# A change to a kernel

A Trainium2 kernel in raw Bass. Each change is traced through the code before it is run; then its result is given, and at the end why.

## The inputs

From the reference program:

~~~python
D_MODEL = 1024
BATCH = 1
SEQ = 256
DEPTH = 2
CHUNK = 64
N_A_LAYERS = DEPTH // 2
N_B_LAYERS = DEPTH - N_A_LAYERS
HEAD_DIM = 64
MIX_WIDTH = D_MODEL
MEM_HEADS = 4
MEM_WIDTH = MEM_HEADS * HEAD_DIM
MIXER_WIDTH = MIX_WIDTH - MEM_WIDTH
POOL_WINDOWS = (2, 4, 8, 16)
POOL_GROUPS = len(POOL_WINDOWS)
POOL_GROUP_WIDTH = MIXER_WIDTH // POOL_GROUPS
ATTN_HEADS = MIXER_WIDTH // HEAD_DIM
KV_HEADS = 4
GQA_GROUP = ATTN_HEADS // KV_HEADS
WINDOW = 128
WINDOW_CHUNKS = WINDOW // CHUNK
ROT_DIM = HEAD_DIM // 4
ROPE_THETA = 500000.0
D_FF = ((8 * D_MODEL // 3 + 127) // 128) * 128
N_MEM = 256
EPS = 1e-6
NEG_INF = -1e30
kernel_name = 'hybrid_pool_swa_sink_yoco_encoder'
_drawn_inputs = setup_inputs
def setup_inputs(seed: int = 0) -> dict:
    key = jax.random.key(seed)
    ks = jax.random.split(key, 26)
    def nrm(k, shape, fan_in):
        return jax.random.normal(k, shape, jnp.float32) * (fan_in ** -0.5)
    def gain(k, shape):
        return 1.0 + 0.05 * jax.random.normal(k, shape, jnp.float32)
    start = jax.random.randint(ks[2], (BATCH, 1), 0, 4096, dtype=jnp.int32) * CHUNK
    positions = (start + jnp.arange(SEQ, dtype=jnp.int32)[None, :]).astype(jnp.int32)
    return {
        'x': jax.random.normal(ks[0], (BATCH, SEQ, D_MODEL), jnp.float32),
        'mem': jax.random.normal(ks[1], (BATCH, N_MEM, D_MODEL), jnp.float32),
        'positions': positions,
        'ffn1_norm': gain(ks[3], (DEPTH, D_MODEL)),
        'ffn1_w_gate_up': nrm(ks[4], (DEPTH, D_MODEL, 2 * D_FF), D_MODEL),
        'ffn1_w_down': nrm(ks[5], (DEPTH, D_FF, D_MODEL), D_FF),
        'mix_norm': gain(ks[6], (DEPTH, D_MODEL)),
        'w_in': nrm(ks[7], (DEPTH, D_MODEL, MIX_WIDTH), D_MODEL),
        'w_out': nrm(ks[8], (DEPTH, MIX_WIDTH, D_MODEL), MIX_WIDTH),
        'pool_w': nrm(ks[9], (N_A_LAYERS, POOL_GROUPS, POOL_GROUP_WIDTH, POOL_GROUP_WIDTH), POOL_GROUP_WIDTH),
        'pool_scale': gain(ks[10], (N_A_LAYERS, MIXER_WIDTH)),
        'attn_q_norm': gain(ks[11], (N_B_LAYERS, HEAD_DIM)),
        'attn_sinks': 0.5 * jax.random.normal(ks[12], (N_B_LAYERS, ATTN_HEADS), jnp.float32),
        'kv_norm': gain(ks[13], (D_MODEL,)),
        'w_kv': nrm(ks[14], (D_MODEL, 2 * KV_HEADS * HEAD_DIM), D_MODEL),
        'k_norm': gain(ks[15], (HEAD_DIM,)),
        'mem_norm': gain(ks[16], (DEPTH, D_MODEL)),
        'w_mem_kv': nrm(ks[17], (DEPTH, D_MODEL, 2 * MEM_WIDTH), D_MODEL),
        'mem_q_norm': gain(ks[18], (DEPTH, HEAD_DIM)),
        'mem_k_norm': gain(ks[19], (DEPTH, HEAD_DIM)),
        'ffn2_norm': gain(ks[20], (DEPTH, D_MODEL)),
        'ffn2_w_gate_up': nrm(ks[21], (DEPTH, D_MODEL, 2 * D_FF), D_MODEL),
        'ffn2_w_down': nrm(ks[22], (DEPTH, D_FF, D_MODEL), D_FF),
    }
def setup_inputs(seed=0):
    import zlib
    import numpy as np
    out = dict(_drawn_inputs(seed))
    spreads = {}
    factors = {'attn_q_norm': 8.0,
     'attn_sinks': 8.0,
     'kv_norm': 7.912,
     'k_norm': 8.0,
     'mem_norm': 8.0,
     'mem_q_norm': 8.0,
     'mem_k_norm': 8.0}
    for name, (base, spread) in spreads.items():
        noise = np.random.default_rng([zlib.crc32(name.encode()), seed]).standard_normal(out[name].shape)
        drawn = base * np.exp(spread * noise) if base else spread * noise
        out[name] = __import__('jax').numpy.asarray(drawn.astype(out[name].dtype))
    for name, factor in factors.items():
        out[name] = (out[name] * factor).astype(out[name].dtype)
    return out
~~~

## The kernel

This version passes the check below. Parts that the changes do not touch are left out, as marked.

~~~python
from contextlib import ExitStack
import numpy as np
import concourse.bass as bass
from concourse import mybir
F32 = mybir.dt.float32
F32R = mybir.dt.float32r
I32 = mybir.dt.int32
ALU = mybir.AluOpType
ACT = mybir.ActivationFunctionType
AX = mybir.AxisListType
P = 128
D = 1024
S = 256
NT = S // P
KC = D // P
FF = ((8 * D // 3 + 127) // 128) * 128
FB = 256
STEPS = FF // FB
HD = 64
MIXER = 768
NHA = MIXER // HD
KVH = 4
GQA = NHA // KVH
MEMH = 4
GROUPS = 4
GW = MIXER // GROUPS
GC = GW // 2
WINDOWS = (2, 4, 8, 16)
CHUNK = 64
ROT = HD // 4
RH = ROT // 2
EPS = 1e-6
NEG_INF = -1e30
SM_SCALE = HD ** -0.5
SLOTS = 3
WARM_PRODUCTS = 13
MAGIC = 1.5 * 2.0 ** 23
SUM_BANK = 0
GU_BANK = 4
TR_BANK = 6
PT_BANK = 4
O_BANK = 6
def two_pi_parts():
    a = np.floor(2 * np.pi * 2 ** 9) / 2 ** 9
    b = np.floor((2 * np.pi - a) * 2 ** 22) / 2 ** 22
    return float(a), float(b), float(2 * np.pi - a - b)
FFN_UNITS = 3 * STEPS
UNIT = {}
# ... lines 49 to 51 left out
    UNIT[_name] = _u
    _u += _n
UNITS = _u
STAGES = list(UNIT)
NORMS = [("h", "main"), ("mem", "side"), ("h", "main"), ("h", "main"), ("h", "side"), ("h", "main"),
         ("mem", "side"), ("h", "main"), ("h", "main")]
SPLITS = ["N0", "N1", "N2", "Y0", "N3", "N4", "N5", "N6", "N7", "Y1", "N8"]
RESID_BEFORE = {0: 0, 2: 1, 3: 2, 4: 3, 5: 3, 7: 4, 8: 5}
HEADNORMS = ["mk0", "mq0", "k1", "mk1", "qa1", "qm1"]
HEADREADY = ["mk0", "k1", "mk1", "qa1", "qm1"]
HEADTS = [("mk0", 0, 6, 0), ("mq0", 0, 0, 1), ("k1", 0, 6, 2), ("mk1", 0, 4, 3),
          ("qa1", 0, 6, 4), ("qa1", 1, 4, 4), ("qm1", 1, 4, 5), ("qm1", 0, 6, 4)]
ROUNDS = [("mem", 0, 0, MEMH, 2 * P), ("mem", 1, 0, MEMH, 2 * P),
          ("band", 0, 0, 8, P), ("band", 1, 0, 8, P), ("band", 0, 8, 4, P), ("band", 1, 8, 4, P),
          ("mem", 0, 0, MEMH, 2 * P), ("mem", 1, 0, MEMH, 2 * P)]
LAYER_ROUNDS = [(0, 2), (2, 8)]
SMALL_LOADS = 18
SOFT = 1024
# ... lines 70 to 91 left out
def encoder_kernel(nc, a, out):
    with ExitStack() as ctx:
        def sb(name, shape, dt=F32):
            return ctx.enter_context(nc.sbuf_tensor(name, shape, dt))
        def sem(name):
            return ctx.enter_context(nc.semaphore(name))
        ps = ctx.enter_context(nc.psum_tensor("ps", [P, 8, 512], F32))
        w_raw = [sb(f"w_raw{s}", [P, 4, 512]) for s in range(SLOTS)]
        w_hi = [sb(f"w_hi{s}", [P, 4, 512], F32R) for s in range(SLOTS)]
        w_lo = [sb(f"w_lo{s}", [P, 4, 512], F32R) for s in range(SLOTS)]
# ... lines 102 to 104 left out
        tr_hi = {n: sb(f"{n}T_hi", [P, KC, S], F32R) for n in ("main", "side")}
        tr_lo = {n: sb(f"{n}T_lo", [P, KC, S], F32R) for n in ("main", "side")}
# ... lines 107 to 112 left out
        mkv_sb = sb("mkv_sb", [P, NT, 512])
# ... lines 114 to 159 left out
        lo_ready = [sem(f"lo_ready{s}") for s in range(SLOTS)]
        weights_used = [sem(f"weights_used{s}") for s in range(SLOTS)]
# ... lines 162 to 166 left out
        split_lo = sem("split_lo")
# ... lines 168 to 175 left out
        mkv_done = sem("mkv_done")
        mkv_ready = sem("mkv_ready")
# ... lines 178 to 186 left out
        head_ready = sem("head_ready")
# ... lines 188 to 205 left out
        out_landed = sem("out_landed")
        def slot(u):
            return u % SLOTS
        def cycle(u):
            return u // SLOTS
        def product_done(eng, t, first_done, count, u):
            if t == 0:
                eng.wait_ge(first_done, count)
            else:
                eng.wait_ge(weights_used[slot(u)], cycle(u) * 2 + 2)
        sum_units = [UNIT["ffn0"] + FFN_UNITS - 1, UNIT["out0"] + 3, UNIT["ffn1"] + FFN_UNITS - 1,
                     UNIT["ffn2"] + FFN_UNITS - 1, UNIT["out1"] + 3, UNIT["ffn3"] + FFN_UNITS - 1]
        def half(w, b):
            return w[:, 2 * b:2 * b + 2, :]
        def split_index(name, t, b):
            return (SPLITS.index(name) * NT + t) * 2 + b
        def head_view(name):
            src = {"mk": mkv_sb[:, :, 0:MEMH * HD], "k": kv_sb[:, :, 0:KVH * HD],
                   "mq": xn[:, :, MIXER:D], "qa": xn[:, :, 0:8 * HD], "qm": xn[:, :, 8 * HD:D]}[name[:-1]]
            return src.rearrange("p t (n d) -> p t n d", d=HD)
        def turn_bank(t, b):
            return SUM_BANK + 2 * t + b
        def score_view(r):
            kind, t, h0, nh, width = ROUNDS[r]
            flat = ps[:, 2 * (r % 2):2 * (r % 2) + 2, :].rearrange("p b n -> p (b n)")
            return flat[:, 0:nh * width].rearrange("p (n k) -> p n k", n=nh)
        def scale_view(r):
            kind, t, h0, nh, width = ROUNDS[r]
            if r < LAYER_ROUNDS[0][1]:
                return head_rs[:, HEADNORMS.index("mq0"), t * MEMH:(t + 1) * MEMH]
            if kind == "mem":
                return head_rs[:, HEADNORMS.index("qm1"), 8 * t + 4:8 * t + 8]
            return head_rs[:, HEADNORMS.index("qa1" if h0 == 0 else "qm1"), 8 * t:8 * t + nh]
        def probs_view(r):
            kind, t, h0, nh, width = ROUNDS[r]
            return probs[:, r % 2, 0:nh * width].rearrange("p (n k) -> p n k", n=nh)
        block = ctx.enter_context(nc.Block())
        @block.sync
        def _(sp):
# ... lines 245 to 250 left out
            def load(u, c, halves):
                if not isinstance(c, int) or c > 0:
                    sp.wait_ge(lo_ready[slot(u)], c * 2)
                for dst, src in halves:
                    sp.dma_start(dst, src).then_inc(raw_landed[slot(u)], 16)
            def load_gate_up(name, i):
                for j in range(2):
                    u = UNIT[name] + j
                    load(u, cycle(u) + i,
                         [(w_raw[slot(u)][:, :, g * FB:(g + 1) * FB],
                           w_gu[name][:, 4 * j:4 * j + 4, g, bass.ds(i * FB, FB)]) for g in range(2)])
            def load_down(name, i):
                u = UNIT[name] + 2
                load(u, cycle(u) + i,
                     [(half(w_raw[slot(u)], b).rearrange("p n d -> p (n d)"),
                       w_dn[name][:, bass.ds(i * 2 + b, 1), :].rearrange("p c d -> p (c d)")) for b in range(2)])
            def load_dense(name, m):
                w = dense[name].rearrange("(k p) n -> p k n", p=P)
                n, j = m // 2, m % 2
                u = UNIT[name] + m
                load(u, cycle(u), [(half(w_raw[slot(u)], b),
                                    w[:, 4 * j + 2 * b:4 * j + 2 * b + 2, n * 512:(n + 1) * 512]) for b in range(2)])
            def first_two(name):
                if name.startswith("ffn"):
                    load_gate_up(name, 0)
                else:
                    load_dense(name, 0)
                    load_dense(name, 1)
# ... lines 279 to 305 left out
        def _(pool):
            step = [0]
            def link(ins):
                step[0] += 1
                ins.then_inc(pool_step, 1)
                pool.wait_ge(pool_step, step[0])
            def load_gain(k):
                if k >= 2:
                    pool.wait_ge(xn_ready, (k - 2) * NT + NT)
                pool.dma_start(gain[:, k % 2, :], gains[k].partition_broadcast(P)).then_inc(gain_landed[k % 2], 16)
            def load_mem():
                pool.dma_start(ycat[:, :, :], a["mem"][0].rearrange("(t p) d -> p t d", p=P)).then_inc(mem_again_landed, 16)
            def row_roots(k):
                for t in range(NT):
                    c = (k % 2) * NT + t
                    pool.wait_ge(row_summed, k * NT + t + 1)
                    link(nc.gpsimd.tensor_scalar(row_ms[:, c:c + 1], row_ss[:, c:c + 1], 1.0 / D, EPS, ALU.mult, ALU.add))
                    nc.gpsimd.tensor_tensor(row_rs[:, c:c + 1], row_ms[:, c:c + 1], minus_half[:, 0:1],
                                            ALU.pow).then_inc(row_scaled, 1)
            def head_roots(name):
                x = HEADNORMS.index(name)
                n = head_view(name).shape[1] * head_view(name).shape[2]
                pool.wait_ge(head_summed, x + 1)
                share, eps = (1.0, EPS * HD) if name[0] == "q" or name[1] == "q" else (1.0 / HD, EPS)
                link(nc.gpsimd.tensor_scalar(head_ms[:, x, 0:n], head_ss[:, x, 0:n], share, eps, ALU.mult, ALU.add))
                nc.gpsimd.tensor_tensor(head_rs[:, x, 0:n], head_ms[:, x, 0:n], minus_half[:, 0:n],
                                        ALU.pow).then_inc(head_scaled, 1)
# ... lines 333 to 368 left out
            head_roots("mq0")
            pool.wait_ge(turned, split_index("Y0", 1, 1) + 1)
            load_mem()
            for k in (3, 4, 5, 6):
# ... lines 373 to 382 left out
        def _(act):
            def high(u, c, part=None):
                s = slot(u)
                act.wait_ge(raw_landed[s], (c + 1) * 32)
                for b in range(2) if part is None else (part,):
                    if not isinstance(c, int) or c > 0:
                        act.wait_ge(weights_used[s], c * 2 + (b - 1))
                    nc.scalar.copy(half(w_hi[s], b), half(w_raw[s], b)).then_inc(hi_ready[s], 1)
            def high_u(u):
                if u < UNITS:
                    high(u, cycle(u))
# ... lines 394 to 408 left out
            def split(name, t, dest):
                for b in range(2):
                    q = split_index(name, t, b)
                    act.wait_ge(turned, q + 1)
                    nc.scalar.copy(tr_hi[dest][:, 4 * b:4 * b + 4, t * P:(t + 1) * P],
                                   ps[:, turn_bank(t, b), :].rearrange("p (k t) -> p k t", k=4)).then_inc(split_hi, 1)
            def silu(c, t, u, used):
                if t == 0:
                    act.wait_ge(gu_done, c + 1)
                else:
                    act.wait_ge(weights_used[slot(u + 1)], used * 2 + 2)
                nc.scalar.activation(silu_g[:, t, :], ps[:, GU_BANK + t, 0:FB], ACT.Silu).then_inc(silu_ready, 1)
            def actT_high(e):
                act.wait_ge(act_turned, e + 1)
                nc.scalar.copy(actT_hi[:, :, :, :].rearrange("p c t n -> p (c t n)"),
                               ps[:, TR_BANK, :]).then_inc(actT_hi_ready, 1)
            def ffn(f, between=None):
                u = UNIT[f"ffn{f}"]
                c0 = f * STEPS
                e0 = f * (STEPS + 1)
                def step(c, first=False):
                    if not first:
                        high(u + 2, c - 1 + cycle(u + 2))
                    silu(c0 + c, 0, u, None)
                    if not first:
                        actT_high(e0 + c - 1)
                    high(u, c + 1 + cycle(u))
                    silu(c0 + c, 1, u, cycle(u + 1) + c)
                    high(u + 1, c + 1 + cycle(u + 1))
                step(0, first=True)
                if between is not None:
                    between()
                step(1)
                with act.Fori(2, STEPS - 1) as i:
                    step(i)
                last = STEPS - 1
                high(u + 2, last - 1 + cycle(u + 2))
                silu(c0 + last, 0, u, None)
                actT_high(e0 + last - 1)
                high_u(u + FFN_UNITS)
                silu(c0 + last, 1, u, cycle(u + 1) + last)
                high_u(u + FFN_UNITS + 1)
                for fc in range(2):
                    act.wait_ge(act_turned, e0 + last + fc + 1)
                    act.wait_ge(weights_used[slot(u + 2)], (last - 1 + cycle(u + 2)) * 2 + fc + 1)
                    nc.scalar.copy(actT_hi[:, fc, :, :].rearrange("p t n -> p (t n)"),
                                   ps[:, TR_BANK + fc, fc * FB:(fc + 1) * FB]).then_inc(actT_hi_ready, 1)
                    high(u + 2, last + cycle(u + 2), fc)
            def head_copy(y):
                name, part, bank, g = HEADTS[y]
                dst = {"mk0": mkT, "mk1": mkT, "k1": kT, "mq0": mqT, ("qm1", 1): mqT}.get(name if part == 0 else (name, part))
                first = 4 * part + (8 if name == "qm1" else 0)
                dst = qT[:, first:first + 4, :] if dst is None else dst[:, :, :]
                if y == 0:
                    act.wait_ge(consts_landed, 16 * SMALL_LOADS)
                    act.wait_ge(ones_ready, 3)
                act.wait_ge(head_turned, y + 1)
                nc.scalar.activation(dst.rearrange("p n t -> p (n t)"),
                                     ps[0:HD, bank:bank + 2, :].rearrange("p b n -> p (b n)"), ACT.Copy,
                                     scale=head_gain_col[:, g:g + 1]).then_inc(headT_ready, 1)
            def z_copy(l, n, t):
                product_done(act, t, z_done, l * 2 + n + 1, UNIT[f"z{l}"] + 2 * n + 1)
                nc.scalar.copy(xn[:, t, n * 512:(n + 1) * 512], ps[:, SUM_BANK + 2 * t + n, :]).then_inc(z_ready, 1)
            def table_of_exp():
                nc.scalar.activation(table_scratch[:, :], table_scratch[:, :], ACT.Exp)
# ... lines 474 to 487 left out
            def attention(l):
                r0, r1 = LAYER_ROUNDS[l]
                exponentials(r0)
                if l == 1:
                    head_copy(6)
                    head_copy(7)
                for r in range(r0 + 1, r1):
                    exponentials(r)
            def proj_high(name, m):
                for j in range(m):
                    high_u(UNIT[name] + 2 + j)
# ... lines 499 to 507 left out
            def split_mem(name):
                split(name, 0, "side")
                split(name, 1, "side")
            def sines():
                act.wait_ge(angle_ready, 1)
                nc.scalar.activation(rope[:, 6, :, :], rope[:, 4, :, :], ACT.Sin)
                nc.scalar.activation(rope[:, 7, :, :], rope[:, 5, :, :], ACT.Sin).then_inc(rope_ready, 1)
# ... lines 515 to 557 left out
            def split_mem_again():
                product_done(act, 1, None, None, UNIT["kv"] + 1)
                split_mem("N6")
# ... lines 561 to 590 left out
        def _(dve):
            step_count = [0]
            def link(ins):
                step_count[0] += 1
                ins.then_inc(dve_step, 1)
                dve.wait_ge(dve_step, step_count[0])
            def low(u, c, part=None):
                s = slot(u)
                for b in range(2) if part is None else (part,):
                    dve.wait_ge(hi_ready[s], c * 2 + (b + 1))
                    nc.vector.tensor_tensor(half(w_lo[s], b), half(w_raw[s], b), half(w_hi[s], b).bitcast(F32),
                                            ALU.subtract).then_inc(lo_ready[s], 1)
            def low_u(u):
                if u < UNITS:
                    low(u, cycle(u))
            def norm_rows(k, t):
                src = h if NORMS[k][0] == "h" else ycat
                c = (k % 2) * NT + t
                name = f"N{k}"
                if t == 0:
                    dve.wait_ge(gain_landed[k % 2], 16 * (k // 2 + 1))
                dve.wait_ge(row_scaled, k * NT + t + 1)
                q = split_index(name, t, 0)
                if q >= 2 * NT:
                    dve.wait_ge(turned, q - 2 * NT + 2)
                nc.vector.scalar_tensor_tensor(out=xn[:, t, :], in0=src[:, t, :], scalar=row_rs[:, c:c + 1],
                                               in1=gain[:, k % 2, :], op0=ALU.mult, op1=ALU.mult).then_inc(xn_ready, 1)
            def split(name, t, dest):
                for b in range(2):
                    q = split_index(name, t, b)
                    hi = tr_hi[dest][:, 4 * b:4 * b + 4, t * P:(t + 1) * P]
                    lo = tr_lo[dest][:, 4 * b:4 * b + 4, t * P:(t + 1) * P]
                    dve.wait_ge(split_hi, q + 1)
                    nc.vector.tensor_tensor(lo, ps[:, turn_bank(t, b), :].rearrange("p (k t) -> p k t", k=4),
                                            hi.bitcast(F32), ALU.subtract).then_inc(split_lo, 1)
            def gated(c, t, turned_before):
                dve.wait_ge(silu_ready, c * 2 + (t + 1))
                if turned_before is not None:
                    dve.wait_ge(act_turned, turned_before)
                nc.vector.tensor_tensor(act_f[:, t, :], ps[:, GU_BANK + t, FB:2 * FB], silu_g[:, t, :],
                                        ALU.mult).then_inc(act_ready, 1)
            def actT_low(e):
                dve.wait_ge(actT_hi_ready, e + 1)
                nc.vector.tensor_tensor(actT_lo[:, :, :, :].rearrange("p c t n -> p (c t n)"), ps[:, TR_BANK, :],
                                        actT_hi[:, :, :, :].rearrange("p c t n -> p (c t n)").bitcast(F32),
                                        ALU.subtract).then_inc(actT_lo_ready, 1)
            def ffn(f, between=None):
                u = UNIT[f"ffn{f}"]
                c0 = f * STEPS
                e0 = f * (STEPS + 1)
                def step(c, first=False):
                    if not first:
                        low(u + 2, c - 1 + cycle(u + 2))
                    gated(c0 + c, 0, None if first else e0 + c)
                    if not first:
                        actT_low(e0 + c - 1)
                    low(u, c + 1 + cycle(u))
                    gated(c0 + c, 1, None)
                    low(u + 1, c + 1 + cycle(u + 1))
                step(0, first=True)
                if between is not None:
                    between()
                step(1)
                with dve.Fori(2, STEPS - 1) as i:
                    step(i)
                last = STEPS - 1
                low(u + 2, last - 1 + cycle(u + 2))
                gated(c0 + last, 0, e0 + last)
                actT_low(e0 + last - 1)
                low_u(u + FFN_UNITS)
                gated(c0 + last, 1, None)
                low_u(u + FFN_UNITS + 1)
                for fc in range(2):
                    dve.wait_ge(actT_hi_ready, e0 + last + fc + 1)
                    nc.vector.tensor_tensor(actT_lo[:, fc, :, :].rearrange("p t n -> p (t n)"),
                                            ps[:, TR_BANK + fc, fc * FB:(fc + 1) * FB],
                                            actT_hi[:, fc, :, :].rearrange("p t n -> p (t n)").bitcast(F32),
                                            ALU.subtract).then_inc(actT_lo_ready, 1)
                    low(u + 2, last + cycle(u + 2), fc)
            def residual(r, weight, tiles=(0, 1)):
                for t in tiles:
                    product_done(dve, t, sum_done, r + 1, sum_units[r])
                    nc.vector.scalar_tensor_tensor(
                        out=h[:, t, :], in0=ps[:, SUM_BANK + 2 * t:SUM_BANK + 2 * t + 2, :].rearrange("p b n -> p (b n)"),
                        scalar=weight, in1=h[:, t, :], op0=ALU.mult, op1=ALU.add).then_inc(h_ready, 1)
            def proj_low(name, m):
                for j in range(m):
                    low_u(UNIT[name] + 2 + j)
            def kv_copy(dst, done, ready, base, name):
                for t in range(NT):
                    product_done(dve, t, done, base // NT + 1, UNIT[name] + 1)
                    nc.vector.tensor_copy(dst[:, t, :], ps[:, GU_BANK + t, :]).then_inc(ready, 1)
                dve.wait_ge(ready, base + NT)
            def head_norm(name):
                x = HEADNORMS.index(name)
                v = head_view(name)
                nt, nh = v.shape[1], v.shape[2]
                n = nt * nh
                sq = probs[:, 0, 0:n * HD].rearrange("p (n d) -> p n d", d=HD)
                rs = head_rs[:, x, 0:n].rearrange("p (t n) -> p t n", t=nt).unsqueeze(3).to_broadcast([P, nt, nh, HD])
                link(nc.vector.tensor_tensor(sq.rearrange("p (t n) d -> p t n d", t=nt), v, v, ALU.mult))
                nc.vector.tensor_reduce(head_ss[:, x, 0:n], sq, AX.X, ALU.add).then_inc(head_summed, 1)
                if name[:-1] in ("mk", "k"):
                    dve.wait_ge(head_scaled, x + 1)
                    ins = nc.vector.tensor_tensor(v, v, rs, ALU.mult)
                    if name[:-1] == "mk":
                        ins.then_inc(head_ready, 1)
                        return
                    link(ins)
                if name == "mq0":
                    return
                nh = min(nh, 4) if name == "qm1" else nh
                n = nt * nh
                v = v[:, :, 0:nh, :]
                g = rot_gain[:, 0 if name == "k1" else 1, :].unsqueeze(1).unsqueeze(1).to_broadcast([P, nt, nh, ROT])
                link(nc.vector.tensor_tensor(v[:, :, :, 0:ROT], v[:, :, :, 0:ROT], g, ALU.mult))
                x1, x2 = v[:, :, :, 0:RH], v[:, :, :, RH:ROT]
                cos, sin = (rope[:, i, :, :].unsqueeze(2).to_broadcast([P, nt, nh, RH]) for i in (6, 7))
                tmp = [rot[:, i, 0:n * RH].rearrange("p (t n d) -> p t n d", t=nt, n=nh) for i in range(4)]
                nc.vector.tensor_tensor(tmp[0], x1, cos, ALU.mult)
                nc.vector.tensor_tensor(tmp[1], x2, sin, ALU.mult)
                nc.vector.tensor_tensor(tmp[2], x2, cos, ALU.mult)
                link(nc.vector.tensor_tensor(tmp[3], x1, sin, ALU.mult))
                link(nc.vector.tensor_tensor(x1, tmp[0], tmp[1], ALU.subtract))
                nc.vector.tensor_tensor(x2, tmp[2], tmp[3], ALU.add).then_inc(head_ready, 1)
            def rope_tables():
                dve.wait_ge(consts_landed, 16 * SMALL_LOADS)
                pos, ang, whole, part, to_cos, to_sin = (rope[:, i, :, :] for i in range(6))
                posf = pos.rearrange("p t d -> p (t d)")[:, 0:NT]
                q1, q2, q3 = two_pi_parts()
# ... lines 721 to 725 left out
                def less(turns, q):
                    link(nc.vector.scalar_tensor_tensor(out=ang, in0=turns, scalar=-q, in1=ang, op0=ALU.mult, op1=ALU.add))
                less(whole, q1)
                less(whole, q2)
                link(nc.vector.tensor_scalar(part, ang, 1.0 / (2 * np.pi), MAGIC, ALU.mult, ALU.add))
                link(nc.vector.tensor_scalar(part, part, -MAGIC, None, ALU.add))
                less(part, q1)
                less(part, q2)
                less(whole, q3)
                less(part, q3)
                link(nc.vector.tensor_scalar(to_sin, ang, 3.1415925, -3.1415925, ALU.min, ALU.max))
                link(nc.vector.tensor_scalar(part, to_sin, -1.0, None, ALU.mult))
                link(nc.vector.tensor_tensor(to_cos, part, to_sin, ALU.min))
                nc.vector.tensor_scalar(to_cos, to_cos, float(np.pi / 2), None, ALU.add).then_inc(angle_ready, 1)
            def maxima(r):
                kind, t, h0, nh, width = ROUNDS[r]
                mx, neg = row_max[:, r % 2, 0:nh], neg_max[:, r % 2, 0:nh]
                dve.wait_ge(score_done, r + 1)
                if r >= 2:
                    dve.wait_ge(probs_ready, 2 * (r - 1))
                link(nc.vector.tensor_reduce(mx, score_view(r), AX.X, ALU.max))
                dve.wait_ge(head_scaled, 2 if r < LAYER_ROUNDS[0][1] else 5 if (kind, h0) == ("band", 0) else 6)
                if kind == "band":
                    s = sinks[:, h0:h0 + nh]
# ... lines 750 to 756 left out
            def probs_copy(r):
                kind, t, h0, nh, width = ROUNDS[r]
                dn = den[:, r % 2, 0:nh]
                if r > 0:
                    dve.wait_ge(o_done, r)
                part = nh * width // 2
                for b in range(2):
                    dve.wait_ge(probs_turned, 2 * r + b + 1)
                    nc.vector.tensor_copy(pT[:, b * part:(b + 1) * part], ps[:, PT_BANK + b, 0:part]).then_inc(pT_ready, 1)
                dve.wait_ge(probs_ready, 2 * r + 2)
                if kind == "band":
                    link(nc.vector.tensor_tensor(dn, dn, sink_p[:, r % 2, 0:nh], ALU.add))
                link(nc.vector.reciprocal(dn, dn))
            def output(r):
                kind, t, h0, nh, width = ROUNDS[r]
                base = h0 * HD + (MIXER if kind == "mem" else 0)
                dve.wait_ge(o_done, r + 1)
                nc.vector.tensor_tensor(
                    ycat[:, t, base:base + nh * HD].rearrange("p (n d) -> p n d", d=HD),
                    ps[:, O_BANK + r % 2, 0:nh * HD].rearrange("p (n d) -> p n d", d=HD),
                    den[:, r % 2, 0:nh].unsqueeze(2).to_broadcast([P, nh, HD]), ALU.mult).then_inc(o_ready, 1)
            def attention(l, after_maxima=None):
                r0, r1 = LAYER_ROUNDS[l]
                maxima(r0)
                maxima(r0 + 1)
                if after_maxima is not None:
                    after_maxima()
                for r in range(r0, r1):
                    probs_copy(r)
                    if r + 2 < r1:
                        maxima(r + 2)
                    if r == r1 - 1:
                        split(f"Y{l}", 0, "main")
                    output(r)
            norm_rows(0, 0)
            norm_rows(0, 1)
            split("N0", 0, "main")
            low_u(0)
            split("N0", 1, "main")
            low_u(1)
            norm_rows(1, 0)
            norm_rows(1, 1)
            def split_mem(name):
                split(name, 0, "side")
                split(name, 1, "side")
            ffn(0, lambda: split_mem("N1"))
            residual(0, 0.5)
            norm_rows(2, 0)
            norm_rows(2, 1)
            proj_low("mkv0", 2)
            kv_copy(mkv_sb, mkv_done, mkv_ready, 0, "mkv0")
            split("N2", 0, "main")
            split("N2", 1, "main")
            head_norm("mk0")
            proj_low("z0", 4)
            dve.wait_ge(z_ready, 2 * NT)
            head_norm("mq0")
            def pool_output(t):
                for g in range(GROUPS):
                    dve.wait_ge(pool_y_done, t + 1)
                    nc.vector.scalar_tensor_tensor(
                        out=ycat[:, t, g * GW:(g + 1) * GW],
                        in0=ps[:, GU_BANK + 2 * t + g // 2, (g % 2) * GW:(g % 2 + 1) * GW],
                        scalar=inv_count[:, t, g:g + 1], in1=pool_scale[:, g * GW:(g + 1) * GW],
                        op0=ALU.mult, op1=ALU.mult).then_inc(pool_y_ready, 1)
            pool_output(0)
            attention(0, lambda: pool_output(1))
            split("Y0", 1, "main")
            proj_low("out0", 3)
            residual(1, 1.0, (0,))
            norm_rows(3, 0)
            low_u(UNIT["out0"] + 5)
            split("N3", 0, "main")
            residual(1, 1.0, (1,))
            norm_rows(3, 1)
            split("N3", 1, "main")
            ffn(1, rope_tables)
            residual(2, 0.5)
            norm_rows(4, 0)
            norm_rows(4, 1)
            split("N4", 0, "side")
            split("N4", 1, "side")
            norm_rows(5, 0)
            norm_rows(5, 1)
            proj_low("kv", 2)
            kv_copy(kv_sb, kv_done, kv_ready, 0, "kv")
            split("N5", 0, "main")
            split("N5", 1, "main")
            norm_rows(6, 0)
            norm_rows(6, 1)
            nc.vector.tensor_copy(v_mixed[0:CHUNK, :], kv_sb[0:CHUNK, 1, 256:512]).then_inc(mixed_ready, 1)
            nc.vector.tensor_copy(v_mixed[CHUNK:P, :], kv_sb[CHUNK:P, 0, 256:512]).then_inc(mixed_ready, 1)
            ffn(2, lambda: split_mem("N6"))
            residual(3, 0.5)
            norm_rows(7, 0)
            norm_rows(7, 1)
            proj_low("mkv1", 2)
            kv_copy(mkv_sb, mkv_done, mkv_ready, NT, "mkv1")
            split("N7", 0, "main")
            split("N7", 1, "main")
            low_u(UNIT["z1"] + 2)
            dve.wait_ge(rope_ready, 1)
            head_norm("k1")
            head_norm("mk1")
            low_u(UNIT["z1"] + 3)
            low_u(UNIT["z1"] + 4)
            dve.wait_ge(z_ready, 3 * NT)
            head_norm("qa1")
            low_u(UNIT["z1"] + 5)
            dve.wait_ge(z_ready, 4 * NT)
            head_norm("qm1")
            attention(1)
            split("Y1", 1, "main")
            proj_low("out1", 3)
            residual(4, 1.0, (0,))
            norm_rows(8, 0)
            low_u(UNIT["out1"] + 5)
            split("N8", 0, "main")
            residual(4, 1.0, (1,))
            norm_rows(8, 1)
            split("N8", 1, "main")
            ffn(3)
            residual(5, 0.5)
        @block.tensor
        def _(pe):
            def turn(name, src, ready, value, tiles=(0, 1)):
                for t in tiles:
                    pe.wait_ge(ready, value(t))
                    for b in range(2):
                        for k in range(4):
                            c = (4 * b + k) * P
                            mm = pe.transpose(ps[:, turn_bank(t, b), k * P:(k + 1) * P], src[:, t, c:c + P], ident[:, :])
                        mm.then_inc(turned, 1)
            def turn_norm(k, tiles=(0, 1)):
                turn(f"N{k}", xn, xn_ready, lambda t: k * NT + t + 1, tiles)
            def three(dst, x_hi, x_lo, wh, wl, start, stop):
                pe.matmul(dst, x_hi, wh, start=start, stop=False)
                pe.matmul(dst, x_hi, wl, start=False, stop=False)
                return pe.matmul(dst, x_lo, wh, start=False, stop=stop)
            def product(u, c, t, dst, src, split_name, wait_src, before_last=None):
                for k in range(KC):
                    s = slot(u + k // 4)
                    kk = k % 4
                    if k == KC - 1 and before_last is not None:
                        before_last()
                    if wait_src and k % 4 == 0:
                        pe.wait_ge(split_lo, split_index(split_name, t, k // 4) + 1)
                    if t == 0 and kk % 2 == 0:
                        pe.wait_ge(lo_ready[s], c[k // 4] * 2 + (kk // 2 + 1))
                    mm = three(dst, tr_hi[src][:, k, t * P:(t + 1) * P], tr_lo[src][:, k, t * P:(t + 1) * P],
                               w_hi[s][:, kk, :], w_lo[s][:, kk, :], k == 0, k == KC - 1)
                    if t == NT - 1 and kk % 2 == 1:
                        if k == KC - 1:
                            return mm, s
                        mm.then_inc(weights_used[s], 1)
                return mm, None
            def projection(name, src, split_name, bank, done, order, blocks=None, tiles=(0, 1), before_last=None):
                if blocks is None:
                    blocks = range(2) if name in ("z0", "z1", "out0", "out1") else range(1)
                for n in blocks:
                    for t in tiles:
                        u = UNIT[name] + 2 * n
                        mm, s = product(u, (cycle(u), cycle(u + 1)), t, ps[:, bank(t, n), :], src, split_name, n == 0,
                                        before_last if n == blocks[-1] and t == NT - 1 else None)
                        if s is not None:
                            mm.then_inc(weights_used[s], 1)
                        elif order(n):
                            mm.then_inc(done, 1)
            def ffn(f, norm, mem_norm=None):
                split_name = f"N{norm}"
                u = UNIT[f"ffn{f}"]
                c0 = f * STEPS
                e0 = f * (STEPS + 1)
                def gate_up(c, t, first=False, before_last=None):
                    if not first or f > 0:
                        pe.wait_ge(act_ready, (c0 + c) * 2 + (t - 1))
                    mm, s = product(u, (cycle(u) + c, cycle(u + 1) + c), t, ps[:, GU_BANK + t, :], "main", split_name, first,
                                    before_last)
                    mm.then_inc(gu_done if s is None else weights_used[s], 1)
                def turn_act(c, split=False):
                    pe.wait_ge(act_ready, (c0 + c) * 2 + 2)
                    for fc in range(2):
                        bank = TR_BANK + (fc if split else 0)
                        for t in range(NT):
                            mm = pe.transpose(ps[:, bank, (fc * NT + t) * P:(fc * NT + t + 1) * P],
                                              act_f[:, t, fc * P:(fc + 1) * P], ident[:, :])
                        if split or fc == 1:
                            mm.then_inc(act_turned, 1)
                def down(c, fc, parts, first=False, last=False):
                    s = slot(u + 2)
                    if parts == 2 or fc == 0:
                        pe.wait_ge(actT_lo_ready, e0 + c + (1 + (fc if parts == 2 else 0)))
                    pe.wait_ge(lo_ready[s], (cycle(u + 2) + c) * 2 + (fc + 1))
                    for t in range(NT):
                        xh, xl = actT_hi[:, fc, t, :], actT_lo[:, fc, t, :]
                        wh = [w_hi[s][:, 2 * fc + n, :] for n in range(2)]
                        wl = [w_lo[s][:, 2 * fc + n, :] for n in range(2)]
                        dst = [ps[:, SUM_BANK + 2 * t + n, :] for n in range(2)]
                        for n in range(2):
                            pe.matmul(dst[n], xh, wh[n], start=first and fc == 0, stop=False)
                        for n in range(2):
                            pe.matmul(dst[n], xh, wl[n], start=False, stop=False)
                        for n in range(2):
                            mm = pe.matmul(dst[n], xl, wh[n], start=False, stop=last and fc == 1)
                        if t == NT - 1:
                            mm.then_inc(weights_used[s], 1)
                        elif last and fc == 1:
                            mm.then_inc(sum_done, 1)
                gate_up(0, 0, first=True, before_last=(lambda: turn_norm(norm, (1,))) if f % 2 == 1 else None)
                gate_up(0, 1, first=True)
                gate_up(1, 0)
                turn_act(0)
# ... lines 969 to 971 left out
                if mem_norm is not None:
                    pe.wait_ge(split_lo, split_index(f"N{mem_norm}", 1, 1) + 1)
                down(0, 0, 1, first=True)
                down(0, 1, 1)
                last = STEPS - 1
# ... lines 977 to 985 left out
                down(last - 1, 0, 1)
                turn_act(last, split=True)
                down(last - 1, 1, 1)
                down(last, 0, 2)
                down(last, 1, 2, last=True)
            def turn_heads(y):
                name, part, bank, _ = HEADTS[y]
                v = head_view(name)
                if name == "mq0":
                    pe.wait_ge(z_ready, 2 * NT)
                else:
                    pe.wait_ge(head_ready, HEADREADY.index(name) + 1)
                if y >= 2:
                    pe.wait_ge(headT_ready, y - 1)
                dst = ps[0:HD, bank:bank + 2, :].rearrange("p b (n t k) -> p (b n) t k", n=2, t=NT)
                for n in range(4):
                    for t in range(NT):
                        mm = pe.transpose(dst[:, n, t, :], v[:, t, 4 * part + n, :], ident[:, :])
                mm.then_inc(head_turned, 1)
            def scores(r):
                kind, t, h0, nh, width = ROUNDS[r]
                dst = score_view(r)
                if r - 2 >= 0:
                    pe.wait_ge(probs_ready, 2 * (r - 1))
                if kind == "band" and t == 0:
                    for n in range(0, nh, 4):
                        pe.matmul(dst[:, n:n + 4, :], ident[:, :], mask[:, :].unsqueeze(1).to_broadcast([P, 4, P]),
                                  start=True, stop=False)
                for n in range(nh):
                    if kind == "mem":
                        mm = pe.matmul(dst[:, n, :], mqT[:, n, t * P:(t + 1) * P], mkT[:, n, :], start=True, stop=True)
                        continue
                    q, k = qT[:, h0 + n, :], kT[:, (h0 + n) // GQA, :]
                    if t == 0:
                        mm = pe.matmul(dst[:, n, :], q[:, 0:P], k[:, 0:P], start=False, stop=(n % 4 == 3))
                    else:
                        pe.matmul(dst[0:CHUNK, n, 0:CHUNK], q[:, P:P + CHUNK], k[:, P:P + CHUNK], start=True, stop=True)
                        pe.matmul(dst[0:CHUNK, n, CHUNK:P], q[:, P:P + CHUNK], k[:, CHUNK:P], start=True, stop=True)
                        mm = pe.matmul(dst[CHUNK:P, n, :], q[:, P + CHUNK:S], k[:, P:S], start=True, stop=True)
                mm.then_inc(score_done, 1)
            def turn_probs(r):
                kind, t, h0, nh, width = ROUNDS[r]
                blocks = nh * width // P // 2
                for b in range(2):
                    pe.wait_ge(probs_ready, 2 * r + b + 1)
                    if r > 0:
                        pe.wait_ge(pT_ready, 2 * (r - 1) + b + 1)
                    for j in range(blocks):
                        c = (b * blocks + j) * P
                        mm = pe.transpose(ps[:, PT_BANK + b, j * P:(j + 1) * P], probs[:, r % 2, c:c + P], ident[:, :])
                    mm.then_inc(probs_turned, 1)
            def values(r):
# ... lines 1038 to 1040 left out
                for n in range(nh):
                    if n % (nh // 2) == 0:
                        pe.wait_ge(pT_ready, 2 * r + n // (nh // 2) + 1)
                    dst = ps[:, O_BANK + r % 2, n * HD:(n + 1) * HD]
                    if kind == "mem":
                        v = mkv_sb[:, :, 256 + n * HD:256 + (n + 1) * HD]
                        for b in range(2):
                            j = (2 * n + b) * P
# ... lines 1049 to 1052 left out
                    if t == 0:
                        mm = pe.matmul(dst, pT[:, n * P:(n + 1) * P], v, start=True, stop=True)
                    else:
                        pe.matmul(dst[0:CHUNK, :], pT[:, n * P:n * P + CHUNK], v_mixed[:, g:g + HD], start=True, stop=True)
                        mm = pe.matmul(dst[CHUNK:P, :], pT[:, n * P + CHUNK:(n + 1) * P], v, start=True, stop=True)
                mm.then_inc(o_done, 1)
            def attention(l, scored=False):
# ... lines 1060 to 1063 left out
                for r in range(r0, r1):
                    turn_probs(r)
                    if l == 1 and r == r0:
                        pe.wait_ge(headT_ready, len(HEADTS))
                    if r + 2 < r1:
                        scores(r + 2)
                    if r == r1 - 1:
                        turn(f"Y{l}", ycat, o_ready, lambda t: r1 - 1, (0,))
                    values(r)
                turn(f"Y{l}", ycat, o_ready, lambda t: r1, (1,))
            def pooled(c0, c1):
                for c in range(c0, c1):
                    dst = ps[0:GC, GU_BANK + c // 2, (c % 2) * S:(c % 2 + 1) * S]
                    cols = slice(c * GC, (c + 1) * GC)
                    pe.matmul(dst, xn[:, 0, cols], band0[:, c // 2, :], start=True, stop=False)
                    mm = pe.matmul(dst[:, P:S], xn[:, 1, cols], band1[:, c // 2, :], start=False, stop=True)
                    if c % 2 == 1:
                        mm.then_inc(pooled_done, 1)
            def pool_products(tiles):
                pe.wait_ge(pooled_ready, 4 * NT)
                for t in tiles:
                    for g in range(GROUPS):
                        dst = ps[:, GU_BANK + 2 * t + g // 2, (g % 2) * GW:(g % 2 + 1) * GW]
                        for c in range(2):
                            mm = pe.matmul(dst, pooledT[t][:, 2 * g + c, :], pool_w[:, g, c, :],
                                           start=(c == 0), stop=(c == 1))
                    mm.then_inc(pool_y_done, 1)
            def to_gu(t, n):
                return GU_BANK + t
            def to_sum(t, n):
                return SUM_BANK + 2 * t + n
            pe.wait_ge(warm_ready, 1)
            for _ in range(WARM_PRODUCTS):
                pe.matmul(ps[:, GU_BANK, :], warm[:, 0:P], warm[:, :], start=True, stop=True)
            pe.wait_ge(ident_landed, 16)
            turn_norm(0)
            ffn(0, 0, mem_norm=1)
            projection("mkv0", "side", "N1", to_gu, mkv_done, lambda n: True)
            turn_norm(2)
            pe.wait_ge(h_ready, NT)
            z0 = ("z0", "main", "N2", to_sum, z_done, lambda n: True)
            projection(*z0, blocks=(0,))
            turn_heads(0)
            projection(*z0, blocks=(1,), tiles=(0,))
            pe.wait_ge(consts_landed, 16 * SMALL_LOADS)
            pe.wait_ge(z_ready, NT)
            pe.wait_ge(mkv_ready, NT)
            pooled(0, 4)
            projection(*z0, blocks=(1,), tiles=(1,))
            pe.wait_ge(headT_ready, 1)
            pe.wait_ge(z_ready, 2 * NT)
            pooled(4, 8)
            turn_heads(1)
            pool_products((0,))
            pe.wait_ge(headT_ready, 2)
            r0 = LAYER_ROUNDS[0][0]
            scores(r0)
            scores(r0 + 1)
            pool_products((1,))
            pe.wait_ge(pool_y_ready, NT * GROUPS)
            attention(0, scored=True)
            projection("out0", "main", "Y0", to_sum, sum_done, lambda n: n == 1, before_last=lambda: turn_norm(3, (0,)))
            ffn(1, 3)
            turn_norm(4)
            projection("kv", "side", "N4", to_gu, kv_done, lambda n: True)
            turn_norm(5)
            pe.wait_ge(kv_ready, NT)
            ffn(2, 5, mem_norm=6)
            projection("mkv1", "side", "N6", to_gu, mkv_done, lambda n: True)
            turn_norm(7)
            pe.wait_ge(h_ready, 4 * NT)
            z1 = ("z1", "main", "N7", to_sum, z_done, lambda n: True)
            projection(*z1, blocks=(0,))
            pe.wait_ge(mkv_ready, 2 * NT)
            projection(*z1, blocks=(1,), tiles=(0,))
            turn_heads(2)
            turn_heads(3)
            projection(*z1, blocks=(1,), tiles=(1,))
            turn_heads(4)
            turn_heads(5)
            pe.wait_ge(headT_ready, 6)
            pe.wait_ge(z_ready, 4 * NT)
            r0 = LAYER_ROUNDS[1][0]
            scores(r0)
            scores(r0 + 1)
            turn_heads(6)
            turn_heads(7)
            pe.wait_ge(headT_ready, len(HEADTS) - 1)
            pe.wait_ge(mixed_ready, 2)
            attention(1, scored=True)
            projection("out1", "main", "Y1", to_sum, sum_done, lambda n: n == 1, before_last=lambda: turn_norm(8, (0,)))
            ffn(3, 8)
_INS = ['x', 'mem', 'positions', 'ffn1_norm', 'ffn1_w_gate_up', 'ffn1_w_down', 'mix_norm', 'w_in', 'w_out',
        'pool_w', 'pool_scale', 'attn_q_norm', 'attn_sinks', 'kv_norm', 'w_kv', 'k_norm',
        'mem_norm', 'w_mem_kv', 'mem_q_norm', 'mem_k_norm', 'ffn2_norm', 'ffn2_w_gate_up', 'ffn2_w_down']
def kernel(**inputs):
    import numpy as _np
    import concourse.bacc as _bacc
    from concourse import mybir as _mybir
    from concourse.bass_utils import run_bass_kernel_spmd as _run
    nc = _bacc.Bacc("TRN2", target_bir_lowering=False, num_devices=1)
    arrays, aps = {}, {}
    for name, value in [(n, inputs[n]) for n in _INS] + list(shape_constants().items()):
        v = _np.ascontiguousarray(value)
        arrays[f"in_{name}_dram"] = v
        aps[name] = nc.dram_tensor(f"in_{name}_dram", v.shape, _mybir.dt.from_np(v.dtype), kind="ExternalInput").ap()
    out = nc.dram_tensor("out_0_dram", (1, S, D), _mybir.dt.float32, kind="ExternalOutput").ap()
# ... lines 1171 to 1174 left out
~~~

## The check

Each version is built for the chip and then run in the instruction-level simulator with its race detector on. The run must end, and the outputs must be finite and agree with the reference within bounds. A version can fail by a data race, a semaphore race, a deadlock, NaN or inf, wrong values, a read of memory that it has not written, or a refusal by the build. The simulator fills memory that was never written with NaN and refuses most reads of bytes that still belong to an earlier tile.

## Change 1, to the kernel above

~~~diff
--- before.py
+++ after.py
@@ -676,6 +676,15 @@
             def proj_low(name, m):
                 for j in range(m):
                     low_u(UNIT[name] + 2 + j)
+            def mkv_copy(part, base, name):
+                cols = slice(part * 256, part * 256 + 256)
+                for t in range(NT):
+                    if part == 1 and t == 1:
+                        dve.wait_ge(weights_used[slot(UNIT[name] + 1)], cycle(UNIT[name] + 1) * 2 + 2)
+                    else:
+                        dve.wait_ge(mkv_done, base // 4 * 3 + 2 * part + t + 1)
+                    nc.vector.tensor_copy(mkv_sb[:, t, cols], ps[:, GU_BANK + 2 * part + t, 0:256]).then_inc(mkv_ready, 1)
+                dve.wait_ge(mkv_ready, base + 2 * part + NT)
             def kv_copy(dst, done, ready, base, name):
                 for t in range(NT):
                     product_done(dve, t, done, base // NT + 1, UNIT[name] + 1)
@@ -804,10 +813,11 @@
             norm_rows(2, 0)
             norm_rows(2, 1)
             proj_low("mkv0", 2)
-            kv_copy(mkv_sb, mkv_done, mkv_ready, 0, "mkv0")
+            mkv_copy(0, 0, "mkv0")
             split("N2", 0, "main")
             split("N2", 1, "main")
             head_norm("mk0")
+            mkv_copy(1, 0, "mkv0")
             proj_low("z0", 4)
             dve.wait_ge(z_ready, 2 * NT)
             head_norm("mq0")
@@ -851,7 +861,8 @@
             norm_rows(7, 0)
             norm_rows(7, 1)
             proj_low("mkv1", 2)
-            kv_copy(mkv_sb, mkv_done, mkv_ready, NT, "mkv1")
+            mkv_copy(0, 4, "mkv1")
+            mkv_copy(1, 4, "mkv1")
             split("N7", 0, "main")
             split("N7", 1, "main")
             low_u(UNIT["z1"] + 2)
@@ -922,6 +933,24 @@
                             mm.then_inc(weights_used[s], 1)
                         elif order(n):
                             mm.then_inc(done, 1)
+            def mem_projection(name, split_name):
+                u = UNIT[name]
+                for part in range(2):
+                    cols = slice(part * 256, part * 256 + 256)
+                    for t in range(NT):
+                        for k in range(KC):
+                            s, kk = slot(u + k // 4), k % 4
+                            if part == 0 and k % 4 == 0:
+                                pe.wait_ge(split_lo, split_index(split_name, t, k // 4) + 1)
+                            if part == 0 and t == 0 and kk % 2 == 0:
+                                pe.wait_ge(lo_ready[s], cycle(u + k // 4) * 2 + (kk // 2 + 1))
+                            mm = three(ps[:, GU_BANK + 2 * part + t, 0:256],
+                                       tr_hi["side"][:, k, t * P:(t + 1) * P], tr_lo["side"][:, k, t * P:(t + 1) * P],
+                                       w_hi[s][:, kk, cols], w_lo[s][:, kk, cols], k == 0, k == KC - 1)
+                            if part == 1 and t == NT - 1 and kk % 2 == 1:
+                                mm.then_inc(weights_used[s], 1)
+                        if part == 0 or t == 0:
+                            mm.then_inc(mkv_done, 1)
             def ffn(f, norm, mem_norm=None):
                 split_name = f"N{norm}"
                 u = UNIT[f"ffn{f}"]
@@ -1098,7 +1127,7 @@
             pe.wait_ge(ident_landed, 16)
             turn_norm(0)
             ffn(0, 0, mem_norm=1)
-            projection("mkv0", "side", "N1", to_gu, mkv_done, lambda n: True)
+            mem_projection("mkv0", "N1")
             turn_norm(2)
             pe.wait_ge(h_ready, NT)
             z0 = ("z0", "main", "N2", to_sum, z_done, lambda n: True)
@@ -1107,7 +1136,7 @@
             projection(*z0, blocks=(1,), tiles=(0,))
             pe.wait_ge(consts_landed, 16 * SMALL_LOADS)
             pe.wait_ge(z_ready, NT)
-            pe.wait_ge(mkv_ready, NT)
+            pe.wait_ge(mkv_ready, 4)
             pooled(0, 4)
             projection(*z0, blocks=(1,), tiles=(1,))
             pe.wait_ge(headT_ready, 1)
@@ -1129,12 +1158,12 @@
             turn_norm(5)
             pe.wait_ge(kv_ready, NT)
             ffn(2, 5, mem_norm=6)
-            projection("mkv1", "side", "N6", to_gu, mkv_done, lambda n: True)
+            mem_projection("mkv1", "N6")
             turn_norm(7)
             pe.wait_ge(h_ready, 4 * NT)
             z1 = ("z1", "main", "N7", to_sum, z_done, lambda n: True)
             projection(*z1, blocks=(0,))
-            pe.wait_ge(mkv_ready, 2 * NT)
+            pe.wait_ge(mkv_ready, 8)
             projection(*z1, blocks=(1,), tiles=(0,))
             turn_heads(2)
             turn_heads(3)
~~~

### Trace

1. The diff, hunk by hunk.
 - DVE helper `mkv_copy(part, base, name)`: reads PSUM bank `GU_BANK + 2 * part + t` (4, 5, 6, 7), columns 0:256. It writes `mkv_sb[:, t, cols]`, waits on `mkv_done` or `weights_used`, and increments `mkv_ready`.
 - DVE layer 0: `kv_copy` becomes `mkv_copy(0, ...)` in the same place, and `mkv_copy(1, ...)` is placed after `head_norm("mk0")`.
 - DVE layer 1: both parts stand together, before `split("N7", ...)`.
 - PE helper `mem_projection`: four groups of 256 columns in banks 4 to 7. `mkv_done` rises three times, and `weights_used` rises during part 1, t=1.
 - PE calls for mkv0 and mkv1 use the helper.
 - The PE waits on `mkv_ready` become 4 and 8.

2. Do the counts of `mkv_done` agree? `if part == 0 or t == 0` increments for (0,0), (0,1) and (1,0), so three per call, giving 3 and then 6. The DVE waits with base 0 are 1, 2 and, for part 1 t=0, 0+2+0+1 = 3. With base 4, `base // 4 * 3` is 3, so the waits are 4, 5, 6. The fourth group has no `mkv_done` and is waited for through `weights_used`. All match.

3. Does `weights_used` keep its old totals? In part 1, t=1, kk=1 and kk=3 give two increments for each of the two units, as `product` gave. The last one rides on the k=7 matmul, which is the last of group (1,1). `cycle(UNIT[name] + 1) * 2 + 2` is reached exactly then. Weight halves are released only in the last pass that reads them: part 0 and part 1 t=0 have finished issuing by then, and matmuls complete in program order. No loader can overwrite a half too soon.

4. Do `mkv_ready` totals fit? Part 0 ends with 2 and waits `0 + 0 + 2`; part 1 ends with 4 and waits `0 + 2 + 2`. In layer 1 the totals are 6 and 8, and the waits are `4 + 0 + 2` and `4 + 2 + 2`. The PE waits of 4 and 8 fit.

5. Can the new order deadlock? Before `mkv_copy(0, 0, ...)` the DVE runs `proj_low("mkv0", 2)`, the low parts of z0 units 0 and 1. With three slots, z0 unit 1 shares mkv0 unit 0's slot, and ACT's `high` waits for `weights_used` there, which rises in part 1, t=1. The PE inside `mem_projection` waits only for `split_lo` of N1 and `lo_ready` of mkv0's own units. Those come earlier on the DVE, so the PE reaches the increments and no cycle closes.

6. Are banks 4 to 7 free when `mem_projection` starts? Banks 6 and 7 held the split `turn_act(last, split=True)` results. The last `down(last, 1, 2, ...)` waits `actT_lo_ready` at `e0 + last + 2`, and that DVE subtract follows ACT's copy of the same bank. Banks 4 and 5 were last read by `silu` and `gated`, and `turn_act(last)` waits for `act_ready` at `(c0 + last) * 2 + 2`. Both pairs are free.

7. Do the new groups accumulate correctly? Each (part, t) owns a different bank and starts with `k == 0`. The Trainium skill on PSUM says a first matmul clears the written-bits of its whole bank and quadrants only, so no other open group suffers. A 256-column fp32 output is 1 KiB, inside one bank. The F32R operands keep their tensors and dtype. The DVE copy has one PSUM input and an SBUF output, which is legal.

8. Who next writes banks 6 and 7 in layer 0, and what holds it back? `HEADTS[0]` is `("mk0", 0, 6, 0)`, so `turn_heads(0)` writes `ps[0:HD, 6:8, :]`: partitions 0 to 63, all 512 columns of both banks. PE order is `mem_projection`, `turn_norm(2)`, the wait `h_ready >= 2`, z0 block 0, then `turn_heads(0)`. The wait inside is `pe.wait_ge(head_ready, HEADREADY.index(name) + 1)`, which is `head_ready >= 1`. For y=0 there is no `headT_ready` wait.

9. What has the DVE done when `head_ready` is 1? Its order is `mkv_copy(0)`, the four N2 split pieces, `head_norm("mk0")`, then `mkv_copy(1)`. The increment is `ins.then_inc(head_ready, 1)` on the multiply in `head_norm("mk0")`, followed by `return`. The two `tensor_copy` reads of banks 6 and 7, columns 0:256, come after it in program order. So `head_ready >= 1` says nothing about them.

10. Could another wait on the PE order those reads before the transposes? Each one in turn:
 - z0 block 0 uses units 0 and 1, whose `lo_ready` comes from `proj_low("mkv0", 2)`, ahead of `mkv_copy(0)`.
 - `split_lo` for N2 comes from splits ahead of `head_norm`.
 - `turn_norm(2)` waits `xn_ready`, and `h_ready >= 2` is from `residual(0, 0.5)`; both are earlier still.
 - `pe.wait_ge(mkv_ready, 4)` is the line that would cover the copies, but it stands after `turn_heads(0)` and after z0 block 1, tile 0.
 Nothing orders the DVE reads of banks 6 and 7 before the PE writes. The old code had no such reads: its copies read banks 4 and 5, next written by `pooled` behind the `mkv_ready` wait.

11. Does timing close it? The PE has z0 block 0 (48 matmuls of 512 columns) to work through, while the DVE runs splits, a square, a reduce, the Pool roots and a multiply before the copies. The copies may well finish first in one run, giving right values. That is no ordering. If they fall together, they are a TensorE write and a VectorE read of one bank and quadrant, which the Trainium skill on PSUM describes as a collision with wrong read data. If the transposes land first, value columns of `mkv_sb` receive mk0 transposes. ACT's `head_copy(0)` also reads banks 6:8, likewise unordered with the DVE reads, though it writes nothing there.

12. Does layer 1 repeat this? Banks 6 and 7 are next written by `turn_heads(2)` (k1), behind `head_ready >= 2`. That increment comes from `head_norm("k1")`, which stands after both `mkv_copy` calls on the DVE, and each ends with a wait on its own `mkv_ready`. That side is ordered.

13. Are `mkv_sb` readers served? `head_norm("mk0")` reads columns 0:256, written by part 0 and waited for with `mkv_ready >= 2`. `values` reads columns 256:512 behind the PE's wait for 4. Part 1 writes disjoint columns from those `turn_heads(0)` reads. Part of `values` is left out, but the PE wait is printed ahead of it.

14. Weighing: counts, capacity, weight release and accumulation hold. The one fault is in layer 0: `mkv_copy(1, 0, "mkv0")` reads banks 6 and 7 after `head_ready` has already licensed `turn_heads(0)` to overwrite them. The missing order exists on every schedule, while wrong values need an unlucky one. The forecast is a data race reported between the DVE copies and the PE transposes of mk0.

Verdict before the run: it fails with a data race (chance of passing: 4 in 100).

### Result

The version failed with a data race.

~~~text
PsumBankConflict: PSUM bank conflict (core 0): PE WRITE(ps) and the earlier DVE READ(ps) both use PSUM bank 6, partitions 0-31, and nothing orders them: the earlier instruction is DVE instruction #134 and engine PE is only synchronized with DVE instructions through #133.
Prior Instruction I-1589 : DVE TensorCopy wait:S[mkv_done]>=3 out=[dt.float32@mkv_sb_set+256:[[1024, 128], [1, 256]]] in=[dt.float32@ps_set+3072:[[4096, 128], [1, 256]]]  update:S[mkv_ready]++1
Current Instruction I-2997 :  PE Matmult wait:S[head_ready]>=1 out=[dt.float32@ps_set+3072:[[4096, 64], [1, 128]]] in=[dt.float32@ident_set:[[128, 128], [1, 128]], dt.float32@mkv_sb_set:[[1024, 128], [1, 64]]] start_tensor_calc=True stop_tensor_calc=True is_transpose=True tile_size=(128, 64) tile_position=(0, 0) 
Prior Instruction Traceback:
  File 
~~~

## Trying a fix

Steps 8 to 10 found it: I-1589 is the copy of `mkv_copy(1, 0, "mkv0")` from bank 6, I-2997 the transpose of `turn_heads(0)`. `head_ready>=1` covers DVE through #133, and the copy is #134. The PE must wait for `mkv_ready` 4 first, which keeps the split copies.

~~~diff
--- before.py
+++ after.py
@@ -1133,9 +1133,9 @@
             z0 = ("z0", "main", "N2", to_sum, z_done, lambda n: True)
             projection(*z0, blocks=(0,))
+            pe.wait_ge(mkv_ready, 4)
             turn_heads(0)
             projection(*z0, blocks=(1,), tiles=(0,))
             pe.wait_ge(consts_landed, 16 * SMALL_LOADS)
             pe.wait_ge(z_ready, NT)
-            pe.wait_ge(mkv_ready, 4)
             pooled(0, 4)
             projection(*z0, blocks=(1,), tiles=(1,))
~~~

Both part 1 copies increment `mkv_ready` before the PE can write banks 6 and 7, and `pooled(0, 4)` remains behind the same wait. The DVE reaches those copies without anything from `turn_heads(0)` or z0 block 1, so no printed cycle closes; `head_copy(0)` follows `head_turned` and is ordered too. Layer 1 already waits for both copies. The remaining risk is a left-out wait on `mkv_done` or another hidden fault. Chance of passing: 89 in 100.

The patched version passed the check.

The run confirms that the moved wait removes the reported conflict and closes no cycle in the simulator; the patched version was not run on a chip. The patch cures the fault and keeps the split copies. It gives up only the freedom of `turn_heads(0)` to start before the part 1 copies end. Placing `mkv_copy(1, 0, "mkv0")` before `head_norm("mk0")` should also mend it (not run), but loses the late copy.

## Why change 1 failed

The deciding rule is the checker's: a PE write and an earlier DVE read of one PSUM bank and quadrant need an order between them. The Trainium skill on PSUM agrees: a TensorE write and a VectorE read on one bank and quadrant at once raise `PSUM_COLLISION` and mostly give wrong read data. A chip is therefore exposed when the two overlap, or when the transposes land first (not run). Before the change, `kv_copy` read banks 4 and 5, and `pooled` waited for it.

The trace in hindsight. The forecast was right, and by the real cause. Steps 8 to 10 decided it, and they hold: the writer of banks 6 and 7, what `head_ready >= 1` covers, and the late `mkv_ready` wait. Recounted: `mkv_done` waits 1, 2, 3 and 4, 5, 6; `mkv_ready` 4 and 8; 48 matmuls in z0 block 0.

Steps 5 and 10 take z0's units to follow mkv0's directly, which rests on the left-out `UNIT` table. Step 11's timing was a guess. Its remark that `head_copy(0)` "writes nothing there" does not make that overlap harmless: on a chip a ScalarE read and a VectorE read of one bank and quadrant collide too. This unordered pair of reads is gone in the patched version, since `head_copy(0)` waits for `head_turned`, which now follows the `mkv_ready` wait. The passing run bears out steps 2 to 7, 12 and 13 for the simulator only.

To carry over. When a change puts results into additional PSUM banks and copies part of them out later, find the next access to each new bank by another engine and check that it is ordered after those later copies, by an increment that shows them complete (their own or a later compute instruction's, for example), not by one made before them on the same engine.
